# A change to a kernel

A Trainium2 kernel in Tile. Each change is traced through the code before it is run; then its result is given, and at the end why.

## The inputs

From the reference program:

~~~python
D_MODEL = 1024
BATCH = 1
SEQ = 256
DEPTH = 2
CHUNK = 128
N_SGU_GROUPS = 8
SGU_WIDTH = D_MODEL
SGU_GROUP = SGU_WIDTH // N_SGU_GROUPS
DIFF_HEAD_DIM = 64
N_DIFF_HEADS = D_MODEL // (2 * DIFF_HEAD_DIM)
DIFF_QK_WIDTH = N_DIFF_HEADS * 2 * DIFF_HEAD_DIM
DIFF_V_WIDTH = N_DIFF_HEADS * 2 * DIFF_HEAD_DIM
Q_BLOCK = 128
ROPE_THETA = 10000.0
N_BRANCH = 2
IN_WIDTH = 2 * SGU_WIDTH + 2 * DIFF_QK_WIDTH + DIFF_V_WIDTH + N_BRANCH * D_MODEL
SPLITS = [SGU_WIDTH, 2 * SGU_WIDTH, 2 * SGU_WIDTH + DIFF_QK_WIDTH,
          2 * SGU_WIDTH + 2 * DIFF_QK_WIDTH,
          2 * SGU_WIDTH + 2 * DIFF_QK_WIDTH + DIFF_V_WIDTH]
D_FF = 2816
ALPHA = (2.0 * DEPTH) ** 0.25
BETA = (8.0 * DEPTH) ** -0.25
LN_EPS = 1e-5
kernel_name = "hybrid_sgu_diffattn_macaron_deepnorm"
_drawn_inputs = setup_inputs
def setup_inputs(seed: int = 0) -> dict:
    key = jax.random.key(seed)
    ks = jax.random.split(key, 20)
    f32 = jnp.float32
    nrm = lambda k, shape, s: jax.random.normal(k, shape, f32) * s
    x = jax.random.normal(ks[0], (BATCH, SEQ, D_MODEL), f32)
    w_in = nrm(ks[1], (DEPTH, D_MODEL, IN_WIDTH), D_MODEL ** -0.5)
    gate_b = nrm(ks[2], (DEPTH, N_BRANCH, D_MODEL), 0.02)
    sgu_ln_g = 1.0 + nrm(ks[3], (DEPTH, SGU_WIDTH), 0.02)
    sgu_ln_b = nrm(ks[4], (DEPTH, SGU_WIDTH), 0.02)
    sgu_w = nrm(ks[5], (DEPTH, N_SGU_GROUPS, CHUNK, CHUNK), CHUNK ** -0.5)
    sgu_b = 1.0 + nrm(ks[6], (DEPTH, N_SGU_GROUPS, CHUNK), 0.02)
    lam = nrm(ks[7], (DEPTH, 4, DIFF_HEAD_DIM), 0.1)
    diff_ln_g = 1.0 + nrm(ks[8], (DEPTH, 2 * DIFF_HEAD_DIM), 0.02)
    w_branch = jnp.concatenate([
        nrm(ks[9], (DEPTH, 1, SGU_WIDTH, D_MODEL), BETA * SGU_WIDTH ** -0.5),
        nrm(ks[10], (DEPTH, 1, DIFF_V_WIDTH, D_MODEL), BETA * DIFF_V_WIDTH ** -0.5)], axis=1)
    w_out = nrm(ks[11], (DEPTH, D_MODEL, D_MODEL), BETA * D_MODEL ** -0.5)
    ffn_w1 = nrm(ks[12], (DEPTH, 2, D_MODEL, D_FF), D_MODEL ** -0.5)
    ffn_w3 = nrm(ks[13], (DEPTH, 2, D_MODEL, D_FF), D_MODEL ** -0.5)
    ffn_w2 = nrm(ks[14], (DEPTH, 2, D_FF, D_MODEL), BETA * D_FF ** -0.5)
    ln_g = 1.0 + nrm(ks[15], (DEPTH, 3, D_MODEL), 0.02)
    ln_b = nrm(ks[16], (DEPTH, 3, D_MODEL), 0.02)
    return {"x": x, "w_in": w_in, "gate_b": gate_b, "sgu_ln_g": sgu_ln_g,
            "sgu_ln_b": sgu_ln_b, "sgu_w": sgu_w, "sgu_b": sgu_b, "lam": lam,
            "diff_ln_g": diff_ln_g, "w_branch": w_branch, "w_out": w_out,
            "ffn_w1": ffn_w1, "ffn_w3": ffn_w3, "ffn_w2": ffn_w2,
            "ln_g": ln_g, "ln_b": ln_b}
def setup_inputs(seed=0):
    import zlib
    import numpy as np
    out = dict(_drawn_inputs(seed))
    spreads = {}
    factors = {'gate_b': 8.0,
     'sgu_ln_g': 161.768,
     'sgu_ln_b': 161.522,
     'sgu_b': 96.049,
     'lam': 3.78,
     'diff_ln_g': 33.259}
    for name, (base, spread) in spreads.items():
        noise = np.random.default_rng([zlib.crc32(name.encode()), seed]).standard_normal(out[name].shape)
        drawn = base * np.exp(spread * noise) if base else spread * noise
        out[name] = __import__('jax').numpy.asarray(drawn.astype(out[name].dtype))
    for name, factor in factors.items():
        out[name] = (out[name] * factor).astype(out[name].dtype)
    return out
~~~

## The kernel

This version passes the check below. Parts that the changes do not touch are left out, as marked.

~~~python
import math
from contextlib import ExitStack, contextmanager, nullcontext
import numpy as np
import concourse.bass as bass
import concourse.tile as tile
from concourse import mybir
from concourse._compat import with_exitstack
from concourse.masks import make_causal_mask, make_identity
F32 = mybir.dt.float32
F32R = mybir.dt.float32r
BF16 = mybir.dt.bfloat16
I32 = mybir.dt.int32
U16 = mybir.dt.uint16
AF = mybir.ActivationFunctionType
ALU = mybir.AluOpType
AX = mybir.AxisListType
P = 128
D = 1024
T = 256
NT = T // P
KT = D // P
DEPTH = 2
DFF = 2816
FT = DFF // P
NB = 5
FB = 4 * NB
FA = FB - 4
HEADS = 8
HD = 64
GROUPS = 8
ALPHA = (2.0 * DEPTH) ** 0.25
EPS = 1e-5
CH = 2048
HC = CH // 2
NEG = -1e30
TAIL = 8
ROPE_THETA = 10000.0
STEP = 1000
WARM = 37
BIG = 3e38
RAW, HL = 4, 8
RSQRT_START = -554050368.0
def lambda_init(layer):
    return 0.8 - 0.6 * math.exp(-0.3 * layer)
@with_exitstack
def trunk(ctx, tc, x, xT, w13a, w13b, w2, wb, wqk, wu, wg, wgr, wbr, wbrr, wo, gateb, gatebr, sgug, sgub, sguwT, sgubias, lam, diffg,
          lng, lnb, lngT, lnbT, cosT, sinT, out):
    nc = tc.nc
    V, A, G, PE = nc.vector, nc.scalar, nc.gpsimd, nc.tensor
    ctx.enter_context(tc.manual_schedule(engines={mybir.EngineType.PE}))
    const = ctx.enter_context(tc.tile_pool(name="const", bufs=1))
    raw_pool = ctx.enter_context(tc.tile_pool(name="raw", bufs=RAW))
    hi_pool = ctx.enter_context(tc.tile_pool(name="hi", bufs=HL))
    lo_pool = ctx.enter_context(tc.tile_pool(name="lo", bufs=HL))
    xs = ctx.enter_context(tc.tile_pool(name="xs", bufs=2))
    act = ctx.enter_context(tc.tile_pool(name="act", bufs=26))
    res = ctx.enter_context(tc.tile_pool(name="res", bufs=2))
    tmp = ctx.enter_context(tc.tile_pool(name="tmp", bufs=2))
    small = ctx.enter_context(tc.tile_pool(name="small", bufs=3))
    psum = ctx.enter_context(tc.tile_pool(name="psum", bufs=4, space=bass.MemoryType.PSUM))
    serial = [0]
    def name(s):
        serial[0] += 1
        return f"{s}_{serial[0]}"
    def bank():
        return psum.tile([P, 512], F32, tag="main", name=name("bank"))
    def side_bank():
        return psum.tile([P, 512], F32, tag="side", name=name("sbank"))
    def slots(s, n, dtype=F32):
        return [act.tile([P, 512], dtype, tag="slot", name=name(s)) for _ in range((n + 1) // 2)]
    def view(tiles, per=2):
        return lambda k: tiles[k // per][:, (k % per) * T : (k % per + 1) * T]
    def both(k):
        return x_cat[k // 4][:, k % 4]
    def parts(f):
        return (lambda k: f(k)[:, :T]), (lambda k: f(k)[:, T:])
    def t512(s, n=3):
        return tmp.tile([P, 512], F32, tag="main", name=name(s), bufs=n)
    def s512(s, n=4):
        return tmp.tile([P, 512], F32, tag="side", name=name(s), bufs=n)
    def sm(s, n, dtype=F32, bufs=2):
        return small.tile([P, n], dtype, tag=f"{s}{n}", name=name(s), bufs=bufs)
    chunk = [0]
    def step():
        chunk[0] += 1
        tc.cur_priority = chunk[0] * STEP
    tc.cur_priority = 0
    @contextmanager
    def soon():
        was = tc.cur_priority
        tc.cur_priority = max(0, was - 2 * STEP)
        yield
        tc.cur_priority = was
    clock = [0.0]
    tasks = []
    def beat(w):
        clock[0] += w
        for task in list(tasks):
            if task[0] <= clock[0]:
                turn(task)
    def turn(task):
        try:
            task[0] = clock[0] + next(task[1])
        except StopIteration:
            tasks.remove(task)
    def beside(task, delay):
        tasks.append([clock[0] + delay, task])
    def finish_tasks():
        while tasks:
            for task in list(tasks):
                turn(task)
    gate, behind_norm = [], [None]
    latest, added, emptied, silu, turned_by, loaded, spread = [None, None], [None], [None], [None], [None], [None], [None]
    def behind(ins):
        return tc.issue_after(ins) if ins is not None else nullcontext()
    def stream(src, width=CH, sub=HC, lent=(), after=(None, None)):
        step()
        raw = raw_pool.tile([P, CH], F32, tag="raw", name=name("raw"))
# ... lines 119 to 125 left out
        for o in range(0, width, HC):
            if o // HC in lent:
                hi, lo = ([act.tile([P, 512], F32R, tag="slot", name=name(n)) for _ in range(2)] for n in ("lhi", "llo"))
                at = [(hi[j], lo[j]) for j in range(2)]
            else:
                hi = hi_pool.tile([P, HC], F32R, tag="hi", name=name("whi"))
                lo = lo_pool.tile([P, HC], F32R, tag="lo", name=name("wlo"))
# ... lines 133 to 140 left out
        return out
    def planes(v):
        return v.bitcast(U16).rearrange("p (w c) -> p w c", w=2)
    def numbers(v):
        return v.bitcast(U16).rearrange("p (c w) -> p w c", w=2)
    def parted(src, out):
        for w in range(2):
            G.tensor_copy(out=planes(out)[:, w], in_=numbers(src)[:, w])
    def moved(src, out):
        return nc.sync.dma_start(out.bitcast(U16).rearrange("p (k t) -> p k t", t=P), src.bitcast(U16),
                                 transpose=True).ins
    def joined(src, out, eng):
        for w in range(2):
            eng.tensor_copy(out=numbers(out)[:, w], in_=planes(src)[:, w])
    def transposed(src, out, via, lead, first, second, eng):
        if lead:
            yield lead
        with behind(behind_norm[0] if lead else None):
            parted(src, out)
        yield first
        with behind(loaded[0]):
            moved(out, via)
        yield second
        joined(via, out, eng)
    def split(hi, lo, src):
        a = A.activation(hi, src, AF.Copy)
        return a.ins, V.tensor_tensor(out=lo, in0=src, in1=hi.bitcast(F32), op=ALU.subtract).ins
    def rsqrt(v, eps, mid=None):
        ve, y = sm("ve", 1), sm("yi", 1, I32)
        V.tensor_scalar(out=ve, in0=v, scalar1=eps, scalar2=None, op0=ALU.add)
        V.tensor_scalar(out=y, in0=ve.bitcast(I32), scalar1=-0.5, scalar2=RSQRT_START, op0=ALU.mult, op1=ALU.add)
        y = y.bitcast(F32)
        for e in (-26 / 27, -8 / 9, -2 / 3):
            a, z = sm("nwa", 1), sm("nwy", 1)
            V.tensor_scalar(out=a, in0=y, scalar1=y, scalar2=ve, op0=ALU.mult, op1=ALU.mult)
            last = V.tensor_scalar(out=z, in0=a, scalar1=3.0 * 2.0 ** e, scalar2=y, op0=ALU.subtract, op1=ALU.mult)
            if mid is not None:
                mid.append(last.ins)
            y = z
        return y
    def rsqrt4(v, scale):
        ve, y = sm("ve", 4), sm("yi", 4, I32)
        G.tensor_scalar(out=ve, in0=v, scalar1=scale, scalar2=None, op0=ALU.mult)
        G.tensor_scalar(out=y, in0=ve.bitcast(I32), scalar1=-0.5, scalar2=RSQRT_START, op0=ALU.mult, op1=ALU.add)
# ... lines 185 to 192 left out
        return y
    def three(ps, xh, xl, w_hi, w_lo, start, stop):
        for n, (w, xx) in enumerate([(w_hi, xh), (w_lo, xh), (w_hi, xl)]):
            PE.matmul(ps, xx, w, start=start and n == 0, stop=stop and n == 2)
    def gemm_a2(srcs, xc, zs, rs=lambda: s512("r"), scale=1.0):
        b, got = [], []
        for src in srcs:
            got += stream(src)
            for hi, _ in got[-2:]:
                b.append(bank())
                for k in range(KT):
                    PE.matmul(b[-1], hi[:, k * P : (k + 1) * P], xc(k), start=k == 0, stop=False)
                beat(0.65)
        for n, (_, lo) in enumerate(got):
            s = slice(n % 2 * T, (n % 2 + 1) * T)
            if n % 2 == 0:
                r, z = rs(), zs(n // 2)
            for k in range(KT):
                PE.matmul(b[n][:, :T], lo[:, k * P : (k + 1) * P], xc(k)[:, :T], start=False, stop=k == KT - 1)
            emptied[0] = A.activation(r[:, s], b[n][:, T:], AF.Copy, scale=scale).ins
            if scale == 1.0:
                a = V.tensor_tensor(out=z[:, s], in0=b[n][:, :T], in1=r[:, s], op=ALU.add)
            else:
                a = V.scalar_tensor_tensor(out=z[:, s], in0=b[n][:, :T], scalar=scale, in1=r[:, s], op0=ALU.mult,
                                           op1=ALU.add)
            added[0] = a.ins
            beat(0.35)
            if n % 2:
                yield n // 2, z
    def rows_b(ps, t, k0, piece, xh, xl, kts, c0=0, n=512, first=0):
        hi, lo = piece
        for j in range(2):
            k, o = k0 + j, j * 512 + c0
            wh, wl = (w[j][:, c0 : c0 + n] if isinstance(w, list) else w[:, o : o + n] for w in (hi, lo))
            three(ps[:, :n], xh(k)[:, t * P : (t + 1) * P], xl(k)[:, t * P : (t + 1) * P], wh, wl,
                  k == first, k == (first - 1) % kts)
        beat(n / 1024)
    def gemm_b(src, kts, xh, xl, done, tail=4, last=()):
        blocks = [[(bank(), c, n) for c, n in (last if t else ()) or ((0, 512),)] for t in range(NT)]
        held = []
        for c in range(0, kts, 4):
            nk = min(4, kts - c)
            for i, piece in enumerate(stream(src[:, c * 512 : (c + nk) * 512], nk * 512)):
                k = c + 2 * i
                if k >= kts - tail:
                    held.append((k, piece))
                    continue
                for t in range(NT):
                    for ps, o, n in blocks[t]:
                        rows_b(ps, t, k, piece, xh, xl, kts, o, n)
        for t in range(NT):
            for ps, o, n in blocks[t]:
                for k, piece in held:
                    rows_b(ps, t, k, piece, xh, xl, kts, o, n)
                done(t, ps[:, :n], o, n)
    def gemm_b2(srcs, xh, xl, done, norm=None, second=(0, 1)):
        lent, after = [()] * 4, [(None, None)] * 4
        if norm:
            lent = [(0, 1), (0,), (), ()]
            after[1:3] = (None, norm.ends[0]), (norm.ends[0], norm.ends[0])
        ps = [[bank() for _ in range(2)] for _ in range(NT)]
        got = [[None] * 4 for _ in range(2)]
        for t in range(NT):
            order = second if t else (0, 1)
            for c in order:
                if norm:
                    norm.ready(t, c)
                    after[3] = [norm.ends[1]] * 2
                for m in range(2):
                    n = 2 * c + m
                    if t == 0:
                        got[m][2 * c : 2 * c + 2] = stream(srcs[m][:, c * CH : (c + 1) * CH], sub=512, lent=lent[n],
                                                           after=after[n])
                    for i in range(2 * c, 2 * c + 2):
                        rows_b(ps[t][m], t, 2 * i, got[m][i], xh, xl, KT, first=order[0] * KT // 2)
            with behind(latest[0] if t == 0 else None):
                done(t, ps[t])
    def gemm_first(srcs, done):
        step()
        ps = [[bank() for _ in range(2)] for _ in range(NT)]
        raw = [[raw_pool.tile([P, CH], F32, tag="raw", name=name("raw")) for _ in range(2)] for _ in range(2)]
        for k0, nk in ((0, 1), (1, 1), (2, 1), (3, 1), (4, 2), (6, 2)):
            xr = slots("xraw", 2)[0][:, : nk * T]
            nc.sync.dma_start(xr, xT[:, k0 * T : (k0 + nk) * T])
            c, k = k0 // 4, k0 % 4
            if nk == 2 or k % 2 == 0:
                w = [[p.tile([P, HC], F32R, tag=n, name=name("w" + n)) for p, n in ((hi_pool, "hi"), (lo_pool, "lo"))]
                     for _ in range(2)]
            for m in range(2):
                (A if k0 + m == 0 else nc.sync).dma_start(raw[c][m][:, k * 512 : (k + nk) * 512],
                                                          srcs[m][:, k0 * 512 : (k0 + nk) * 512])
            x = x_cat[c][:, k : k + nk]
            split(x[:, :, :T], x[:, :, T:], xr.rearrange("p (k t) -> p k t", k=nk))
            ws = [[[v[:, (k + j) % 2 * 512 : (k + j) % 2 * 512 + 512] for v in w[m]] for m in range(2)]
                  for j in range(nk)]
            for j in range(nk):
                for m in range(2):
                    split(*ws[j][m], raw[c][m][:, (k + j) * 512 : (k + j + 1) * 512])
            end = k0 + nk == KT
            for ts in ((0,), (1,)) if end else ((0, 1),):
                for j in range(nk):
                    for m in range(2):
                        hi, lo = ws[j][m]
                        for y, o in ((hi, 0), (hi, T), (lo, 0)):
                            for t in ts:
                                PE.matmul(ps[t][m], x[:, j, o + t * P : o + (t + 1) * P], y,
                                          start=k0 + j == 0 and o == 0 and y is hi,
                                          stop=k0 + j == KT - 1 and y is lo)
                        beat(0.25 * len(ts))
                if end:
                    done(ts[0], ps[ts[0]])
    warm = const.tile([P, P], BF16, name="warm")
    V.memset(warm, 0.0)
    A.activation(sm("first", 1), warm[:, :1], AF.Silu)
    b = side_bank()
    for _ in range(WARM):
        PE.matmul(b[:, :P], warm, warm, start=True, stop=True)
    x_cat = [xs.tile([P, 4, 512], F32R, tag="x", name=name("x")) for _ in range(2)]
    ident = const.tile([P, P], F32, name="ident")
    make_identity(nc, ident)
    mask = const.tile([P, T], F32, name="mask")
    cos_t = const.tile([P, T], F32, name="cos_t")
    sin_t = const.tile([P, T], F32, name="sin_t")
    dgs = const.tile([P, DEPTH], F32, name="dgs")
    gbh = const.tile([P, DEPTH, 2, KT], F32, name="gbh")
    ln_g, ln_b = (const.tile([P, DEPTH, 3, KT], F32, name=n) for n in ("ln_g", "ln_b"))
    neg_lam = []
    x_tok = [res.tile([P, D], F32, tag="y", name=name("xtok")) for _ in range(NT)]
    def setup(after):
# ... lines 322 to 324 left out
        for dst, src in ((x_tok[0], x[:P, :]), (x_tok[1], x[P:, :]), (cos_t, cosT), (sin_t, sinT), (dgs, diffg),
# ... lines 326 to 329 left out
            V.tensor_copy(first[:, :1], after)
            G.dma_start(dst, src)
        yield 12
        with behind(added[0]):
            V.tensor_scalar(out=gbh, in0=gbh, scalar1=0.5, scalar2=None, op0=ALU.mult)
        pr = s512("lampr").rearrange("p (l f d) -> p l f d", l=DEPTH, f=4)[:, :, :2]
        for j in range(2):
            with behind(added[0]):
                V.tensor_tensor(out=pr[:, :, j], in0=lam_t[:, :, 2 * j], in1=lam_t[:, :, 2 * j + 1], op=ALU.mult)
        ls = const.tile([P, DEPTH, 2], F32, name="ls")
        V.tensor_reduce(out=ls, in_=pr, op=ALU.add, axis=AX.X)
        A.activation(ls, ls, AF.Exp)
        for l in range(DEPTH):
            nl = const.tile([P, 1], F32, name=f"neg_lam{l}")
            V.tensor_scalar(out=nl, in0=ls[:, l, 1:2], scalar1=ls[:, l, 0:1], scalar2=-lambda_init(l),
                            op0=ALU.subtract, op1=ALU.add)
            neg_lam.append(nl)
            with behind(added[0]):
                V.tensor_scalar(out=dgs[:, l : l + 1], in0=dgs[:, l : l + 1], scalar1=1.0 - lambda_init(l),
                                scalar2=None, op0=ALU.mult)
    def bc_load(src, after):
        t = res.tile([P, D], F32, tag="bc", name=name("bc"), bufs=2)
        V.tensor_copy(t[:, :1], after)
        spread[0] = G.dma_start(t, src.partition_broadcast(P)).ins
        return t
    class Norm:
        def __init__(self, l, i, scale, eps, after, last=False):
            self.scale, self.eps, self.last, self.done = scale, eps, last, set()
            self.ends, self.xhi, self.xlo, self.mid = [None] * NT, {}, {}, []
            self.gT, self.bT = (v[:, l, i] for v in (ln_g, ln_b))
            self.y = x_tok
            self.group = 256 if last else 512
            self.st = [sm("st", D // self.group * 6, bufs=2) for _ in range(NT)]
            self.g, self.b = bc_load(lng[l, i], after), bc_load(lnb[l, i], after)
            if last:
                A.activation(self.g, self.g, AF.Copy, scale=-0.5)
                self.minus = s512("minus")
                A.activation(self.minus[:, :P], ident, AF.Copy, scale=-1.0)
                self.eps_t = self.minus[:, 2 * P : 2 * P + 1]
                V.memset(self.eps_t, eps)
                with behind(silu[0]):
                    A.activation(sm("first", 1), mask[:, :1], AF.Sqrt)
            else:
                self.via = []
                self.x = [xs.tile([P, 4, 512], F32R, tag="x", name=name("x")) for _ in range(2)]
        def part(self, t, c, ps):
            s = slice(c, c + ps.shape[1])
            with behind(self.xlo.get((0, 0))):
                V.scalar_tensor_tensor(out=self.y[t][:, s], in0=self.y[t][:, s], scalar=self.scale, in1=ps,
                                       op0=ALU.mult, op1=ALU.add)
            for o in range(s.start, s.stop, self.group):
                g = o // self.group * 6
                V.bn_stats(out=self.st[t][:, g : g + 6], in_=self.y[t][:, o : o + self.group])
            if self.last and t == NT - 1 and s.stop < D:
                V.tensor_tensor(out=self.y[t][:, s], in0=self.y[t][:, s], in1=self.g[:, s], op=ALU.mult)
        def finish(self, t, waits):
            y = self.y[t]
            mv = sm("mv", 2)
            V.bn_aggr(out=mv, in_=self.st[t])
            if not self.last:
                r = rsqrt(mv[:, 1:2], self.eps, self.mid if t else None)
                for s in (slice(512, D), slice(0, 512)):
                    self.ends[t] = V.tensor_scalar(out=y[:, s], in0=y[:, s], scalar1=mv[:, 0:1], scalar2=r,
                                                   op0=ALU.subtract, op1=ALU.mult).ins
                beside(self.turned(t, waits), 0)
                self.via.append(s512("nvia"))
                if t == 0:
                    parted(y[:, 512:], self.via[t])
                else:
                    for n in range(NT):
                        beside(self.sent(n), (1.2, 3.2)[n])
                return
            cuts = [slice(*c) for c in ((768, D), (512, 768), (0, 512))]
            ve, sd, r, a = (sm(n, 1) for n in ("ve", "nwy", "nwa", "nwy"))
            G.tensor_scalar(out=ve, in0=mv[:, 1:2], scalar1=self.eps, scalar2=None, op0=ALU.add)
            A.activation(sd, mv[:, 1:2], AF.Sqrt, bias=self.eps_t)
            rows = [y[:, s] for s in cuts]
            if t == NT - 1:
                rows[1:] = [side_bank()[:, : s.stop - s.start] for s in cuts[1:]]
                for b, s in zip(rows[1:], cuts[1:]):
                    PE.matmul(b, ident, y[:, s], start=True, stop=False)
                diag = self.minus[:, P : 2 * P]
                A.activation(diag, self.minus[:, :P], AF.Copy, scale=mv[:, 0:1])
                for b, s in zip(rows[1:], cuts[1:]):
                    PE.matmul(b, diag, self.g[:, s], start=False, stop=True)
            for s in cuts[: 1 if t == NT - 1 else 3]:
                V.scalar_tensor_tensor(out=y[:, s], in0=y[:, s], scalar=mv[:, 0:1], in1=self.g[:, s],
                                       op0=ALU.subtract, op1=ALU.mult)
            V.reciprocal(out=r, in_=sd)
            V.tensor_scalar(out=a, in0=r, scalar1=r, scalar2=ve, op0=ALU.mult, op1=ALU.mult)
            V.tensor_scalar(out=r, in0=a, scalar1=3.0, scalar2=r, op0=ALU.subtract, op1=ALU.mult)
            for n, (s, v) in enumerate(zip(cuts, rows)):
                V.scalar_tensor_tensor(out=y[:, s], in0=v, scalar=r, in1=self.b[:, s], op0=ALU.mult, op1=ALU.add)
                (nc.sync, A)[n % 2].dma_start(out[t * P : (t + 1) * P, s], y[:, s])
        def turned(self, t, wait):
            yield wait
            self.done.add((t, 0))
            b = side_bank()
            for k in range(4):
                PE.transpose(b[:, k * P : (k + 1) * P], self.y[t][:, k * P : (k + 1) * P], ident)
            self.affine(t, 0, b, s512("xf"), 4)
            yield (9, 8.2)[t]
            with behind(self.xlo[1, 1]):
                for v, op in ((self.g, ALU.mult), (self.b, ALU.add)):
                    V.tensor_tensor(out=self.y[t], in0=self.y[t], in1=v, op=op)
        def sent(self, t):
            p, v = self.via[t], s512("ntwo")
            with behind(loaded[0]):
                gate.append([3, moved(p, v)])
            yield (0.2, 1.7)[t]
            self.done.add((t, 1))
            with soon():
                A.activation(numbers(p)[:, 0], planes(v)[:, 0], AF.Copy)
                behind_norm[0] = G.tensor_copy(out=numbers(p)[:, 1], in_=planes(v)[:, 1]).ins
            self.affine(t, 1, p, p, 2)
            if t == 0:
                with soon():
                    p, y = self.via[1], self.y[1][:, 512:]
                    A.activation(planes(p)[:, 0], numbers(y)[:, 0], AF.Copy)
                    G.tensor_copy(out=planes(p)[:, 1], in_=numbers(y)[:, 1])
        def affine(self, t, h, src, xf, n):
            with soon():
                for k in range(0, 4, n):
                    for j in range(k, k + n):
                        s, f = slice(j * P, (j + 1) * P), slice(h * 4 + j, h * 4 + j + 1)
                        A.activation(xf[:, s], src[:, s], AF.Identity, scale=self.gT[:, f], bias=self.bT[:, f])
                    hi, lo = (self.x[h][:, k : k + n, o + t * P : o + (t + 1) * P] for o in (0, T))
                    with behind(self.mid[1] if (t, h) == (0, 1) else None):
                        last = split(hi, lo, xf[:, k * P : (k + n) * P].rearrange("p (k t) -> p k t", k=n))
            self.xhi[t, h], self.xlo[t, h] = last
            if (t, h) == (1, 1):
                latest[:] = last
        def ready(self, t, h):
            assert (t, h) in self.done, (t, h)
        def close(self):
            nonlocal x_cat
            if not self.last:
                x_cat = self.x
            return self
    def ffn(l, f, i, norm, last=False):
        xh, xl = parts(both)
        h_hi = [act.tile([P, 512], F32R, tag="slot", name=name("hhi")) for _ in range(FT // 2)]
        h_lo = [act.tile([P, 512], F32R, tag="slot", name=name("hlo")) for _ in range(FT // 2)]
        hh, hl = view(h_hi), view(h_lo)
        def front(n, wait):
            def done(t, ps):
                pool, tag = ((act, "val"), (res, "bc"))[n % 2]
                p = pool.tile([P, D], F32, tag=tag, name=name("planes"), bufs=2).rearrange("p (w c) -> p w c", w=2)
                s = p[:, 1]
                with behind(norm.xhi[1, 0] if norm and (n, t) == (0, 0) else None):
                    silu[0] = A.activation(s, ps[0], AF.Silu).ins
                added[0] = V.tensor_tensor(out=s, in0=s, in1=ps[1], op=ALU.mult).ins
                beside(turned(n, t, s, p, wait[t]), 0)
                if norm is None and (n, t) == (1, 0):
                    beside(setup(s[:, :1]), 0)
            return done
        def turned(n, t, s, p, wait):
            lead = 3.5 if n == 0 and norm else 0
            yield from transposed(s, p[:, 0], p[:, 1], lead, wait - lead, 0.6, G)
            x = p[:, 0].rearrange("p (k t) -> p k t", k=4)
            yield 0.6
            for j in range(2):
                k = (n * 4 if n < NB - 1 else FT - 4) // 2 + j
                hi, lo = (v[k].rearrange("p (k t) -> p k t", k=2)[:, :, t * P : (t + 1) * P] for v in (h_hi, h_lo))
                f = x[:, 2 * j : 2 * j + 2]
                with behind(silu[0]):
                    A.activation(hi, f, AF.Copy)
                with behind(added[0]):
                    V.tensor_tensor(out=lo, in0=f, in1=hi.bitcast(F32), op=ALU.subtract)
        for n in range(NB):
            srcs = [w13b[l, f, m * NB + n] for m in range(2)]
            if n == 0 and norm is None:
                gemm_first(srcs, front(n, (10.3, 10.3)))
            else:
                gemm_b2(srcs, xh, xl, front(n, (13.3, 10.3)), norm=norm if n == 0 else None)
        for j in range(FA, FT - 4, 2):
            for m, z in gemm_a2([w13a[l, f, j - FA + m] for m in range(2)], both, lambda m: t512("silu")):
                s = z[:, :T]
                silu[0] = A.activation(s, s, AF.Silu).ins
                V.tensor_tensor(out=s, in0=s, in1=z[:, T:], op=ALU.mult)
                split(hh(j + m), hl(j + m), s)
        ln = Norm(l, i, 2.0 * ALPHA, 4.0 * EPS, s[:, :1], last)
        gemm_b(w2[l, f, 0], FT, hh, hl, lambda t, p, c, n: ln.part(t, 0, p))
        def done(t, p, c, n):
            ln.part(t, 512 + c, p)
            if c + n == 512:
                ln.finish(t, (2, 2.2)[t])
        gemm_b(w2[l, f, 1], FT, hh, hl, done, tail=14, last=((0, 256), (256, 256)) if last else ())
        return ln.close()
    def mixer(l, i, norm):
        xh, xl = parts(both)
        V_, VAL_ = 0, 1
        val = [act.tile([P, 2, 512], F32, tag="val", name=name("val"), bufs=2) for _ in range(NT)]
        def got_val(t, ps):
            for h in range(2):
                A.activation(val[t][:, h], ps[h], AF.Copy)
        gemm_b2([wb[l, VAL_, 0], wb[l, VAL_, 1]], xh, xl, got_val, norm=norm)
        hb = slots("hb", 2 * KT, F32R)
        def rope(src, scale):
            (_, z), = gemm_a2([src], both, lambda m: slots("z", 2)[0], lambda: t512("r"), scale)
            sw, r = t512("swap"), slots("qk", 2)[0]
            for h in range(2):
                nc.sync.dma_start(sw[h::2, :], z[1 - h :: 2, :])
            r3, z3, s3 = (v.rearrange("p (j t) -> p j t", j=2) for v in (r, z, sw))
            c, s = (v.unsqueeze(1).to_broadcast([P, 2, T]) for v in (cos_t, sin_t))
            V.tensor_tensor(out=r3, in0=z3, in1=c, op=ALU.mult)
            turned_by[0] = G.tensor_tensor(out=s3, in0=s3, in1=s, op=ALU.mult).ins
            def rest():
                with behind(added[0]):
                    V.tensor_tensor(out=r, in0=r, in1=sw, op=ALU.add)
                yield 0
            beside(rest(), 1.55)
            return r
        def attend(hp, qT, kT):
# ... lines 544 to 546 left out
            def rows(z, m, j, o, n):
                return z[m * HD : (m + 1) * HD, j * T + o : j * T + o + n]
            def scores(t):
                nk = (t + 1) * P
                banks = [side_bank() for _ in range(2)]
                for j in range(2):
                    for m in range(2):
                        PE.matmul(banks[m][:, j * nk : (j + 1) * nk], rows(qT, m, j, t * P, P), rows(kT, m, j, 0, nk),
                                  start=True, stop=True)
                return banks
            def exps(t, banks):
                nk = (t + 1) * P
                pp = []
                for m in range(2):
                    o = m * 4 + t * 2
                    p = s512("pp", 4)[:, : 2 * nk]
                    for j in range(2):
                        s, a = slice(j * nk, (j + 1) * nk), slice(o + j, o + j + 1)
                        V.tensor_tensor_reduce(out=p[:, s], in0=banks[m][:, s], in1=mask[:, T - nk :], scale=-1.0,
                                               scalar=BIG, op0=ALU.add, op1=ALU.min, accum_out=mx[:, a])
                        A.activation(p[:, s], p[:, s], AF.Exp, bias=mx[:, a], scale=-1.0, accum_out=sums[:, a])
                    pp.append(p)
                return pp
            def less(t, pp, out):
                nk = (t + 1) * P
                for j in range(2):
                    s = slice(j * nk, (j + 1) * nk)
                    V.scalar_tensor_tensor(out=out[:, s], in0=pp[1][:, s], scalar=c4[:, t * 2 + j : t * 2 + j + 1],
                                            in1=pp[0][:, s], op0=ALU.mult, op1=ALU.add)
                return out
# ... lines 577 to 648 left out
        def gate_rows(br):
            gr = [slots("gr", 2)[0] for _ in range(NT)]
            grow.append(gr)
            def done(t, ps, c, n):
                added[0] = V.tensor_tensor(out=gr[t], in0=ps, in1=gbias[:, br * 512 : (br + 1) * 512], op=ALU.add).ins
                emptied[0] = A.activation(gr[t], gr[t], AF.Tanh, scale=0.5).ins
            gemm_b(wgr[l, br, 0], KT, xh, xl, done, tail=TAIL)
        def gate_columns(br):
            gt = slots("gate", KT // 2)
            gates.append(gt)
            for c in range(KT // 4):
                (_, b), = gemm_a2([wg[l, br, c]], both, lambda m: t512("gz"), lambda: t512("r"))
                for n in range(2):
                    s, k = slice(n * T, (n + 1) * T), KT // 2 + c * 2 + n
                    A.activation(gt[c][:, s], b[:, s], AF.Tanh, scale=0.5, bias=gbh[:, l, br, k : k + 1])
# ... lines 664 to 668 left out
        def u_part(gps):
            for gp in gps:
                uu = slots("u", 2)[0]
                us.append(uu)
                (_, uu), = gemm_a2([wu[l, gp]], both, lambda m: uu)
                A.activation(uu, uu, AF.Gelu)
        u_part((0, 1))
        vg = [act.tile([P, 2, 512], F32, tag="val", name=name("vg"), bufs=2) for _ in range(NT)]
        vst = [sm("vst", 12, bufs=2) for _ in range(NT)]
        for h in range(2):
            def got_v(t, ps, c, n):
                A.activation(vg[t][:, h], ps, AF.Gelu)
                V.bn_stats(out=vst[t][:, h * 6 : h * 6 + 6], in_=vg[t][:, h])
            gemm_b(wb[l, V_, h], KT, xh, xl, got_v)
        def settle():
            for t in range(NT):
                mv = sm("mv", 2)
                V.bn_aggr(out=mv, in_=vst[t])
                r = rsqrt(mv[:, 1:2], EPS)
                for h in range(2):
                    s = slice(h * 512, h * 512 + 512)
                    V.scalar_tensor_tensor(out=vg[t][:, h], in0=vg[t][:, h], scalar=mv[:, 0:1], in1=g_bc[:, s],
                                            op0=ALU.subtract, op1=ALU.mult)
                    V.scalar_tensor_tensor(out=vg[t][:, h], in0=vg[t][:, h], scalar=r, in1=b_bc[:, s],
                                            op0=ALU.mult, op1=ALU.add)
                    yield 1
# ... lines 695 to 722 left out
        for gp in range(GROUPS // 2):
            beside(spatial(gp), 7.4 + 1.1 * gp)
        u_part((2, 3))
        m_hi, m_lo = [], []
        def branch_rows(br, h):
            def done(t, ps, c, n):
                g = grow[br][t]
                a = V.scalar_tensor_tensor(out=g, in0=g, scalar=1.0, in1=ps, op0=ALU.add, op1=ALU.mult)
                if br == 0:
                    a = V.tensor_tensor(out=g, in0=g, in1=grow[1][t], op=ALU.add)
                    beside(turned(t, g, grow[1][t]), 0)
                added[0] = a.ins
            gemm_b(wbrr[l, br, 0], KT, lambda k: h[k][:, :T], lambda k: h[k][:, T:], done, tail=8)
        def turned(t, g, p):
            if t == 0:
                parted(g, p)
            else:
                A.activation(planes(p)[:, 0], numbers(g)[:, 0], AF.Copy)
                G.tensor_copy(out=planes(p)[:, 1], in_=numbers(g)[:, 1])
            yield (3.7, 4.6)[t]
            with behind(loaded[0]):
                moved(p, g)
            joined(g, p, G)
            if t:
                yield 0.9
            for j in range(2):
                hi, lo = (v[j].rearrange("p (k t) -> p k t", k=2)[:, :, t * P : (t + 1) * P] for v in (m_hi, m_lo))
                f = p.rearrange("p (k t) -> p k t", k=4)[:, 2 * j : 2 * j + 2]
                with behind(settled[0] if t else emptied[0]):
                    A.activation(hi, f, AF.Copy)
                with behind(settled[1] if t else added[0]):
                    V.tensor_tensor(out=lo, in0=f, in1=hi.bitcast(F32), op=ALU.subtract)
        def branch_columns(br, h, groups):
            for cs in groups:
                for n, b in gemm_a2([wbr[l, br, c] for c in cs], lambda k: h[k], lambda m: t512("bz")):
                    g = gates[br][cs[n]]
                    V.scalar_tensor_tensor(out=g, in0=g, scalar=1.0, in1=b, op0=ALU.add, op1=ALU.mult)
                    yield cs[n], g
        branch_rows(1, hb)
        for _ in branch_columns(1, hb, ((0, 1),)):
            pass
        m_hi += slots("mhi", KT, F32R)
        m_lo += slots("mlo", KT, F32R)
        branch_rows(0, ha)
        for c, m in branch_columns(0, ha, ((0,), (1,))):
            V.tensor_tensor(out=m, in0=m, in1=gates[1][c], op=ALU.add)
            settled = split(m_hi[KT // 4 + c], m_lo[KT // 4 + c], m)
        ln = Norm(l, i, 2.0 * ALPHA, 4.0 * EPS, m[:, :1])
        def done(t, ps):
            for h in range(2):
                ln.part(t, h * 512, ps[h])
            ln.finish(t, (2, 2.2)[t])
        gemm_b2([wo[l, 0], wo[l, 1]], view(m_hi), view(m_lo), done, second=(1, 0))
        return ln.close()
    norm = None
    for l in range(DEPTH):
        norm = ffn(l, 0, 0, norm)
        norm = mixer(l, 1, norm)
        norm = ffn(l, 1, 2, norm, last=l == DEPTH - 1)
_INS = ["x", "xT", "w13a", "w13b", "w2", "wb", "wqk", "wu", "wg", "wgr", "wbr", "wbrr", "wo", "gateb", "gatebr", "sgug",
        "sgub", "sguwT", "sgubias", "lam", "diffg", "lng", "lnb", "lngT", "lnbT", "cosT", "sinT"]
def _layout(i):
    c = np.ascontiguousarray
    L = DEPTH
    f = {k: np.asarray(v) for k, v in i.items()}
    x = f["x"].reshape(T, D)
    o = {"x": x, "xT": c(x.reshape(T, KT, P).transpose(2, 1, 0)).reshape(P, KT * T)}
    def cols(w):
        k, n = w.shape[-2:]
        w = w.reshape(*w.shape[:-2], k // P, P, n // P, P)
        a = w.ndim
        return w.transpose(*range(a - 4), a - 2, a - 3, a - 4, a - 1)
    def pairs(w):
        w = cols(w)
        lead = w.shape[:-4]
        n = w.shape[-4]
        w = w.reshape(*lead, n // 2, 2, P, KT, P)
        a = w.ndim
        return c(w.transpose(*range(a - 4), a - 3, a - 4, a - 2, a - 1)).reshape(*lead, n // 2, P, CH)
    def halves(w):
        k, n = w.shape[-2:]
        w = w.reshape(*w.shape[:-2], k // P, P, n // 512, 512)
        a = w.ndim
        w = c(w.transpose(*range(a - 4), a - 2, a - 3, a - 4, a - 1))
        return w.reshape(*w.shape[:-2], (k // P) * 512)
    w13 = f["ffn_w1"], f["ffn_w3"]
    a, b = FA * P, (FT - 4) * P
    o["w13a"] = c(np.stack([cols(w[..., a:b]) for w in w13], axis=4)).reshape(L, 2, FT - FB, P, CH)
    o["w13b"] = c(np.concatenate([halves(np.concatenate([w[..., :a], w[..., b:]], axis=-1)) for w in w13], axis=2))
    o["w2"] = halves(f["ffn_w2"])
    u, v, q, k, val, ga, gb = (f["w_in"][:, :, s * D : (s + 1) * D] for s in range(7))
    o["wb"] = np.stack([halves(w) for w in (v, val)], axis=1)
    q, k = (w.reshape(L, D, -1, 2, HD // 2).swapaxes(-1, -2).reshape(w.shape) for w in (q, k))
    o["wqk"] = np.stack([pairs(w) for w in (q, k)], axis=2)
    o["wu"] = pairs(u)
    o["wg"] = np.stack([pairs(w[..., 512:]) for w in (ga, gb)], axis=1)
    o["wgr"] = np.stack([halves(w[..., :512]) for w in (ga, gb)], axis=1)
    o["wbr"] = pairs(f["w_branch"][..., 512:])
    o["wbrr"] = halves(f["w_branch"][..., :512])
    o["gatebr"] = c(f["gate_b"].reshape(L, 2, D)[..., :512]).reshape(L, D)
    o["wo"] = halves(f["w_out"])
# ... lines 824 to 836 left out
    for k, a, b in (("cosT", cs, cs), ("sinT", -sn, sn)):
        o[k] = c(np.tile(np.stack([a, b], axis=1).reshape(HD, T), (2, 1)))
    return o
def kernel(**inputs):
# ... lines 841 to 845 left out
    for n in _INS:
        a = np.ascontiguousarray(arrays[n])
        feed[f"in_{n}"] = a
        args.append(nc.dram_tensor(f"in_{n}", a.shape, mybir.dt.from_np(a.dtype), kind="ExternalInput").ap())
    out = nc.dram_tensor("out_x", (T, D), F32, kind="ExternalOutput").ap()
# ... lines 851 to 855 left out
~~~

## The check

Each version is built for the chip and then run in the instruction-level simulator with its race detector on. The run must end, and the outputs must be finite and agree with the reference within bounds. A version can fail by a data race, a semaphore race, a deadlock, NaN or inf, wrong values, a read of memory that it has not written, or a refusal by the build. The simulator fills memory that was never written with NaN and refuses most reads of bytes that still belong to an earlier tile. Tile gives a tile its slot at its first write; tiles of one tag take their slots in the order in which the code first writes them, while other ready work may be reordered; a deadlock over slots is found when the kernel is built.

## Change 1, to the kernel above

~~~diff
--- before.py
+++ after.py
@@ -245,7 +245,7 @@
                 for k, piece in held:
                     rows_b(ps, t, k, piece, xh, xl, kts, o, n)
                 done(t, ps[:, :n], o, n)
-    def gemm_b2(srcs, xh, xl, done, norm=None, second=(0, 1)):
+    def gemm_b2(srcs, xh, xl, done, norm=None, second=(0, 1), each=None):
         lent, after = [()] * 4, [(None, None)] * 4
         if norm:
             lent = [(0, 1), (0,), (), ()]
@@ -265,6 +265,8 @@
                                                            after=after[n])
                     for i in range(2 * c, 2 * c + 2):
                         rows_b(ps[t][m], t, 2 * i, got[m][i], xh, xl, KT, first=order[0] * KT // 2)
+                    if each and c == order[1]:
+                        each(t, m, ps[t][m])
             with behind(latest[0] if t == 0 else None):
                 done(t, ps[t])
     def gemm_first(srcs, done):
@@ -374,7 +376,7 @@
                 self.x = [xs.tile([P, 4, 512], F32R, tag="x", name=name("x")) for _ in range(2)]
         def part(self, t, c, ps):
             s = slice(c, c + ps.shape[1])
-            with behind(self.xlo.get((0, 0))):
+            with behind(self.xlo.get((0, 0)) if c else None):
                 V.scalar_tensor_tensor(out=self.y[t][:, s], in0=self.y[t][:, s], scalar=self.scale, in1=ps,
                                        op0=ALU.mult, op1=ALU.add)
             for o in range(s.start, s.stop, self.group):
@@ -388,16 +390,23 @@
             V.bn_aggr(out=mv, in_=self.st[t])
             if not self.last:
                 r = rsqrt(mv[:, 1:2], self.eps, self.mid if t else None)
-                for s in (slice(512, D), slice(0, 512)):
+                halves = slice(0, 512), slice(512, D)
+                if t:
+                    self.via += [t512("nvia") for _ in halves]
+                for h in (0, 1) if t else (1, 0):
+                    s = halves[h]
                     self.ends[t] = V.tensor_scalar(out=y[:, s], in0=y[:, s], scalar1=mv[:, 0:1], scalar2=r,
                                                    op0=ALU.subtract, op1=ALU.mult).ins
-                beside(self.turned(t, waits), 0)
-                self.via.append(s512("nvia"))
+                    if t:
+                        self.ends[t] = self.plane(V, t, h, 1)
                 if t == 0:
-                    parted(y[:, 512:], self.via[t])
+                    self.via.append(s512("nvia"))
+                    for w in range(2):
+                        self.ends[t] = self.plane(V, 0, 1, w)
+                    beside(self.turned(waits), 0)
                 else:
-                    for n in range(NT):
-                        beside(self.sent(n), (1.2, 3.2)[n])
+                    beside(self.sent(), 1.2)
+                    beside(self.tokens(1), 10.8)
                 return
             cuts = [slice(*c) for c in ((768, D), (512, 768), (0, 512))]
             ve, sd, r, a = (sm(n, 1) for n in ("ve", "nwy", "nwa", "nwy"))
@@ -421,41 +430,59 @@
             for n, (s, v) in enumerate(zip(cuts, rows)):
                 V.scalar_tensor_tensor(out=y[:, s], in0=v, scalar=r, in1=self.b[:, s], op0=ALU.mult, op1=ALU.add)
                 (nc.sync, A)[n % 2].dma_start(out[t * P : (t + 1) * P, s], y[:, s])
-        def turned(self, t, wait):
+        def plane(self, eng, t, h, w):
+            p, y = planes(self.via[t + h - 1])[:, w], numbers(self.y[t][:, h * 512 : (h + 1) * 512])[:, w]
+            return (A.activation(p, y, AF.Copy) if eng is A else eng.tensor_copy(out=p, in_=y)).ins
+        def turned(self, wait):
             yield wait
-            self.done.add((t, 0))
             b = side_bank()
             for k in range(4):
-                PE.transpose(b[:, k * P : (k + 1) * P], self.y[t][:, k * P : (k + 1) * P], ident)
-            self.affine(t, 0, b, s512("xf"), 4)
-            yield (9, 8.2)[t]
+                PE.transpose(b[:, k * P : (k + 1) * P], self.y[0][:, k * P : (k + 1) * P], ident)
+            self.affine(0, 0, b, s512("xf"), (4,))
+            yield 9
+            yield from self.tokens(0)
+        def tokens(self, t):
             with behind(self.xlo[1, 1]):
                 for v, op in ((self.g, ALU.mult), (self.b, ALU.add)):
                     V.tensor_tensor(out=self.y[t], in0=self.y[t], in1=v, op=op)
-        def sent(self, t):
-            p, v = self.via[t], s512("ntwo")
+            yield 0
+        def sent(self):
+            two = [s512("ntwo")]
             with behind(loaded[0]):
-                gate.append([3, moved(p, v)])
-            yield (0.2, 1.7)[t]
-            self.done.add((t, 1))
+                gate.append([3, moved(self.via[0], two[0])])
+            yield 0.2
+            self.affine(0, 1, self.via[0], self.via[0], (2, 2), two[0])
             with soon():
-                A.activation(numbers(p)[:, 0], planes(v)[:, 0], AF.Copy)
-                behind_norm[0] = G.tensor_copy(out=numbers(p)[:, 1], in_=planes(v)[:, 1]).ins
-            self.affine(t, 1, p, p, 2)
-            if t == 0:
-                with soon():
-                    p, y = self.via[1], self.y[1][:, 512:]
-                    A.activation(planes(p)[:, 0], numbers(y)[:, 0], AF.Copy)
-                    G.tensor_copy(out=planes(p)[:, 1], in_=numbers(y)[:, 1])
-        def affine(self, t, h, src, xf, n):
+                for h in range(2):
+                    self.plane(A, 1, h, 0)
+            yield 0.4
+            two += [s512("ntwo") for _ in range(2)]
+            for h in range(2):
+                last = moved(self.via[1 + h], two[1 + h])
+            gate.append([2, last])
+            yield 0.7
+            self.affine(1, 0, self.via[1], self.via[1], (1, 1, 2), two[1])
+            yield 1.7
+            self.affine(1, 1, self.via[2], self.via[2], (2, 2), two[2])
+        def affine(self, t, h, src, xf, pieces, two=None):
+            self.done.add((t, h))
+            k = 0
             with soon():
-                for k in range(0, 4, n):
+                for n in pieces:
+                    if two is not None and k % 2 == 0:
+                        for w in range(2):
+                            i, o = planes(two)[:, w, k * P : (k + 2) * P], numbers(src)[:, w, k * P : (k + 2) * P]
+                            if w:
+                                behind_norm[0] = G.tensor_copy(out=o, in_=i).ins
+                            else:
+                                A.activation(o, i, AF.Copy)
                     for j in range(k, k + n):
                         s, f = slice(j * P, (j + 1) * P), slice(h * 4 + j, h * 4 + j + 1)
                         A.activation(xf[:, s], src[:, s], AF.Identity, scale=self.gT[:, f], bias=self.bT[:, f])
                     hi, lo = (self.x[h][:, k : k + n, o + t * P : o + (t + 1) * P] for o in (0, T))
-                    with behind(self.mid[1] if (t, h) == (0, 1) else None):
+                    with behind(self.mid[0] if (t, h) == (0, 1) else None):
                         last = split(hi, lo, xf[:, k * P : (k + n) * P].rearrange("p (k t) -> p k t", k=n))
+                    k += n
             self.xhi[t, h], self.xlo[t, h] = last
             if (t, h) == (1, 1):
                 latest[:] = last
@@ -513,7 +540,7 @@
         def done(t, p, c, n):
             ln.part(t, 512 + c, p)
             if c + n == 512:
-                ln.finish(t, (2, 2.2)[t])
+                ln.finish(t, 1.9)
         gemm_b(w2[l, f, 1], FT, hh, hl, done, tail=14, last=((0, 256), (256, 256)) if last else ())
         return ln.close()
     def mixer(l, i, norm):
@@ -522,7 +549,8 @@
         val = [act.tile([P, 2, 512], F32, tag="val", name=name("val"), bufs=2) for _ in range(NT)]
         def got_val(t, ps):
             for h in range(2):
-                A.activation(val[t][:, h], ps[h], AF.Copy)
+                with behind(norm.xhi[1, 0]):
+                    A.activation(val[t][:, h], ps[h], AF.Copy)
         gemm_b2([wb[l, VAL_, 0], wb[l, VAL_, 1]], xh, xl, got_val, norm=norm)
         hb = slots("hb", 2 * KT, F32R)
         def rope(src, scale):
@@ -768,11 +796,8 @@
             V.tensor_tensor(out=m, in0=m, in1=gates[1][c], op=ALU.add)
             settled = split(m_hi[KT // 4 + c], m_lo[KT // 4 + c], m)
         ln = Norm(l, i, 2.0 * ALPHA, 4.0 * EPS, m[:, :1])
-        def done(t, ps):
-            for h in range(2):
-                ln.part(t, h * 512, ps[h])
-            ln.finish(t, (2, 2.2)[t])
-        gemm_b2([wo[l, 0], wo[l, 1]], view(m_hi), view(m_lo), done, second=(1, 0))
+        gemm_b2([wo[l, 0], wo[l, 1]], view(m_hi), view(m_lo), lambda t, ps: ln.finish(t, 1.9), second=(1, 0),
+                each=lambda t, h, ps: ln.part(t, h * 512, ps))
         return ln.close()
     norm = None
     for l in range(DEPTH):
~~~

### Trace

1. The diff, hunk by hunk.
- `gemm_b2` gains `each=None`, called as `each(t, m, ps[t][m])` when `c == order[1]`; it touches the four main PSUM banks.
- `part`: the `behind(self.xlo.get((0, 0)))` edge now applies only when `c` is nonzero.
- `finish`: for t = 1, two `t512("nvia")` tiles (tmp pool, tag "main", 3 buffers) join `self.via`; the halves run in the order 0, 1 and each is followed by `self.plane(V, t, h, 1)`. For t = 0, one `s512("nvia")` (tag "side", 4 buffers) and two `plane` calls. One `sent` task and a `tokens(1)` task replace the earlier tasks.
- New `plane`, `tokens`; `turned`, `sent`, `affine` rewritten. Transposes use `self.via[0]`, `self.via[1 + h]` and three `s512("ntwo")` tiles.
- `ffn`: `ln.finish(t, 1.9)`. `mixer`: `got_val` goes behind `norm.xhi[1, 0]`, and the output product uses `each`.

2. Does `each` read a bank before its accumulation ends? `rows_b` stops at `k == (first - 1) % kts`. For t = 0, order (0, 1), first = 0, the stop is k = 7, in c = 1 = `order[1]`. For t = 1, order (1, 0), first = 4, the stop is k = 3, in c = 0 = `order[1]`. `each` follows the inner `i` loop, so all four k values of that c have been issued, and Tile orders VectorE behind the matmuls of that bank. This closes.

3. Is `part` harmed by losing its edge for c = 0? `behind` only adds an issue-order edge on one engine. The data relation between `y`, `ps` and the statistics stays with Tile's tracking. This closes.

4. Do the `ready` assertions hold? Take C1 as the clock at `finish(1)`. `turned(0)` is added at `finish(0)`, wakes at the next beat (+0.5), yields 1.9, and runs at +2.5. `finish(1)` is at +3.5 after `gemm_b` (seven held pieces of 0.5) or +4.0 after `gemm_b2` (eight beats), so (0, 0) is done. `sent` wakes at C1+1.5, then at C1+2.0 calls `affine(0, 1, ...)`, just before c = 1 asks for `ready(0, 1)`. It resumes at C1+2.5 for the two DMAs, C1+3.5 for (1, 0), and C1+5.5 for (1, 1). The requests come at C1+4.0 and C1+6.0. This counts only printed beats; part of `stream` is left out. The assertions hold on that count.

5. Do `xhi[1, 0]` and `xlo[1, 1]` exist when indexed? `got_val` and the first `front` of t = 0 run at C1+4.0, after `affine(1, 0)` at C1+3.5. `tokens(0)` runs near C1+7.5 or C1+8.0 and `tokens(1)` at C1+11.0 when an `ffn` follows and C1+11.3 when the mixer follows, after C1+5.5. Both precede the first "bc" write of `front(1)` at C1+12.0, so the scale tiles are released in trace order. This closes.

6. Do the "side" slots run into a cycle? First writes in code order are `via[0]`, `xf`, `two[0]`, `two[1]`, `two[2]`: five tiles over four buffers. `xf` is finished by the split of (0, 0), which does not depend on `two[2]`. The fifth tile can therefore get a slot. No cycle shows here.

7. Which tile does each `plane` call write? The line is `p, y = planes(self.via[t + h - 1])[:, w], numbers(self.y[t][:, h * 512 : (h + 1) * 512])[:, w]`. The list after `finish(1)` is: index 0 the side tile, index 1 and index 2 the two main tiles.
- t = 0, h = 1: 0 + 1 - 1 = 0. Both planes w = 0, 1 of `via[0]` are written.
- t = 1, h = 0: 1 + 0 - 1 = 0. The write goes to `via[0]` again.
- t = 1, h = 1: 1 + 1 - 1 = 1. The write goes to `via[1]`.
Index 2 is never produced by any of these calls.

8. Could the readers use the same numbering? `sent` runs `last = moved(self.via[1 + h], two[1 + h])` for h = 0 and 1, so it reads `via[1]` for half 0 and `via[2]` for half 1. `affine(1, 0, self.via[1], ...)` and `affine(1, 1, self.via[2], ...)` agree with that numbering. The writer and the readers disagree at both halves of t = 1.

9. Does anything else write `via[2]` before the DMA? The V calls in `finish(1)` write indices 0 and 1 with w = 1. The A calls, `self.plane(A, 1, h, 0)`, write the same indices with w = 0. The only other writer of `via[2]` is `affine(1, 1, ...)`, through `numbers(src)`, 1.7 clock units after the DMA is traced and fed by that DMA's result. At C1+2.5 `moved(self.via[2], two[2])` therefore takes a source that has had no first write. It has no slot of its own yet, and no bytes in it were ever put there. Every norm except the last does this, the first in layer 0's first `ffn`, so it does not depend on a schedule.

10. What would follow for the values? `via[0]` gets plane 1 overwritten from token block 1, half 0, during `finish(1)`, before `moved(self.via[0], two[0])`. The low or high 16-bit words of token block 0, half 1 would be mixed with those of another block. `via[1]` carries half 1 of token block 1 although it is consumed as half 0. These are finite wrong values, but they need the run to go past step 9.

11. The remaining places. The plane copies are 16-bit SBUF operands on VectorE and ScalarE and are legal there. The consecutive transposing DMAs are all issued from `nc.sync`, one stream; the Trainium skill's DMA page describes the corruption for transposes on different streams. In `affine`, pieces (1, 1, 2) restore words at k = 0 and k = 2 only, which covers four blocks in pairs. These close.

12. Weighing: the unwritten `via[2]` read is certain on every schedule and comes at the first norm; the mixed planes of step 10 are also certain but show only at the output comparison. The forecast is a failure by a read of a tile that nothing wrote, reported at the build or by the simulator at that transposing DMA. Wrong values, or a refusal by the build, is the next possibility.

Verdict before the run: it reads memory that it has not written, or goes out of bounds (chance of passing: 2 in 100).

### Result

The version read memory that it had not written, or went out of bounds.

~~~text
RuntimeError: Attempt to read data for sbuf tensor nvia_273_1696 (id: 260) accessed memory that's potentially conflicting with
  - silu_182_1168 (line 78, id: 174)
~~~

## Trying a fix

Step 9 found this fault. The message's `nvia_273_1696` fits `via[2]`, a main-tag tile that nothing wrote before the transposing DMA; `silu_182_1168`, to which line 78 belongs, is an earlier tile of that tag. The writer needs the readers' numbering 0, 1, 2.

~~~diff
--- before.py
+++ after.py
@@ -432,5 +432,5 @@
                 (nc.sync, A)[n % 2].dma_start(out[t * P : (t + 1) * P, s], y[:, s])
         def plane(self, eng, t, h, w):
-            p, y = planes(self.via[t + h - 1])[:, w], numbers(self.y[t][:, h * 512 : (h + 1) * 512])[:, w]
+            p, y = planes(self.via[2 * t + h - 1])[:, w], numbers(self.y[t][:, h * 512 : (h + 1) * 512])[:, w]
             return (A.activation(p, y, AF.Copy) if eng is A else eng.tensor_copy(out=p, in_=y)).ins
         def turned(self, wait):
~~~

With `2 * t + h - 1` the pairs (0, 1), (1, 0) and (1, 1) write tiles 0, 1 and 2, each in both planes before its DMA, so the unwritten read and the mixed values of step 10 both go. No tile is added, but the third main buffer now gets its first write during `finish(1)`. A slot cycle there, or a fault at a left-out line, is the remaining risk; neither shows in the printed order, so a pass is likely. Chance of passing: 93 in 100.

The patched version passed the check.

The run confirms that the one-line index change is enough in the simulator; the patched version was not run on a chip. The patch cures the fault: `plane` now fills the tiles that `sent` transposes. It adds no order and gives up no part of the change. The pass found no slot cycle and no fault at a left-out line, the two risks that the forecast named. No other printed place needs the same mend. The try's "third main buffer" is wrong: the tile that now gets its first write during `finish(1)` is `via[2]`, the third tile of `via` but the second of the norm's two main-tag tiles.

## Why change 1 failed

The deciding rule is that the simulator refuses most reads of bytes that still belong to an earlier tile, this transposing DMA's among them. It comes from the check and the message; the index mismatch comes from the code.

On a chip the fault would do harm too: by the code, stale bytes would be transposed into activations, and plane 1 of `via[0]` would be overwritten before its transpose (not run).

The earlier kernel kept one tile per token block, and its writers and readers agreed on it: `self.via[0]` for block 0 and `self.via[1]` for block 1.

The trace in hindsight. The forecast was right, by the right cause. Steps 7 and 8 decided it: running `t + h - 1` by hand against the readers' `1 + h` exposed index 2 as unwritten, and step 9 closed off other writers.

Step 9 is false in "1.7 clock units after the DMA is traced": the DMA is followed by `yield 0.7` and then `yield 1.7`, so `affine(1, 1, ...)` comes 2.4 units later by the yields, or 3.0 by the trace's own beats (C1+2.5 to C1+5.5). The order is unaffected.

Step 10's overwritten `via[0]` follows from the code as a second effect of the same index; no run showed it alone, and the patched version lacks it. The pass also bears out steps 4 to 6 for the simulator; step 4 left part of `stream` uncounted.

To carry over. When a change computes a list index in a writer helper and spells it out separately in the readers, tabulate both for every call and confirm each tile read has been written first.
